# A change to a kernel

A Trainium2 kernel in raw Bass for eight cores. Each change is traced through the code before it is run; then its result is given, and at the end why.

## The inputs

From the reference program:

~~~python
D_MODEL = 1024
BATCH = 1
SEQ = 2048
DEPTH = 2
DEC_BATCH = 8
DEC_SEQ = 8
PAST_LEN = 8192
PAGE_SIZE = 128
SB_HEADS = 8
SB_HEAD_DIM = 64
SB_WIDTH = SB_HEADS * SB_HEAD_DIM
SB_BLOCK = 128
SB_BIAS_INIT = -6.0
GDN_HEADS = 4
GDN_DK = 128
GDN_DV = 128
GDN_QK_WIDTH = GDN_HEADS * GDN_DK
GDN_V_WIDTH = GDN_HEADS * GDN_DV
GDN_QKV_WIDTH = 2 * GDN_QK_WIDTH + GDN_V_WIDTH
GDN_CONV = 4
GDN_CHUNK = 64
SC_WIDTH = D_MODEL
SC_CONV = 3
AB_IN_COLS = 4 * SB_WIDTH + GDN_QKV_WIDTH + GDN_V_WIDTH + 2 * GDN_HEADS
AB_MIX_WIDTH = SB_WIDTH + GDN_V_WIDTH
L_AB = (DEPTH + 1) // 2
L_C = DEPTH // 2
NORM_EPS = 1e-6
kernel_name = "stickbreak_gdn_shortconv_hybrid_step"
_drawn_inputs = setup_inputs
def setup_inputs(seed: int = 0) -> dict:
    key = jax.random.key(seed)
    ks = jax.random.split(key, 24)
    f32 = jnp.float32
    n_pages = PAST_LEN // PAGE_SIZE
    n_used = DEC_BATCH * n_pages
    n_pool = n_used + max(1, n_used // 4)
    page_table = jax.random.permutation(ks[0], n_pool)[:n_used].reshape(DEC_BATCH, n_pages).astype(jnp.int32)
    dt = jnp.exp(jax.random.uniform(ks[1], (L_AB, GDN_HEADS), f32, np.log(1e-3), np.log(1e-1)))
    return {
        "x_prompt": jax.random.normal(ks[2], (BATCH, SEQ, D_MODEL), f32),
        "x_sample": jax.random.normal(ks[3], (DEC_BATCH, DEC_SEQ, D_MODEL), f32),
        "cache_sb_k": jax.random.normal(ks[4], (L_AB, n_pool, PAGE_SIZE, SB_HEADS, SB_HEAD_DIM), f32),
        "cache_sb_v": jax.random.normal(ks[5], (L_AB, n_pool, PAGE_SIZE, SB_HEADS, SB_HEAD_DIM), f32),
        "state_gdn": jax.random.normal(ks[6], (L_AB, DEC_BATCH, GDN_HEADS, GDN_DK, GDN_DV), f32) * GDN_DK ** -0.5,
        "state_gdn_conv": jax.random.normal(ks[7], (L_AB, DEC_BATCH, GDN_CONV - 1, GDN_QKV_WIDTH), f32),
        "state_sconv": jax.random.normal(ks[8], (L_C, DEC_BATCH, SC_CONV - 1, SC_WIDTH), f32),
        "page_table": page_table,
        "norm_w": 1.0 + 0.02 * jax.random.normal(ks[9], (DEPTH, D_MODEL), f32),
        "ab_w_in": jax.random.normal(ks[10], (L_AB, D_MODEL, AB_IN_COLS), f32) * D_MODEL ** -0.5,
        "ab_sb_bias": SB_BIAS_INIT + 0.5 * jax.random.normal(ks[19], (L_AB, SB_HEADS), f32),
        "ab_conv_w": jax.random.normal(ks[11], (L_AB, GDN_CONV, GDN_QKV_WIDTH), f32) * GDN_CONV ** -0.5,
        "ab_a_log": jnp.log(jax.random.uniform(ks[12], (L_AB, GDN_HEADS), f32, 1.0, 16.0)),
        "ab_dt_bias": dt + jnp.log(-jnp.expm1(-dt)),
        "ab_out_norm_w": 1.0 + 0.02 * jax.random.normal(ks[13], (L_AB, GDN_DV), f32),
        "ab_w_out": jax.random.normal(ks[14], (L_AB, AB_MIX_WIDTH, D_MODEL), f32) * AB_MIX_WIDTH ** -0.5,
        "sc_w_in": jax.random.normal(ks[15], (L_C, D_MODEL, 4 * SC_WIDTH), f32) * D_MODEL ** -0.5,
        "sc_conv_w": jax.random.normal(ks[16], (L_C, SC_CONV, SC_WIDTH), f32) * SC_CONV ** -0.5,
        "sc_w_out": jax.random.normal(ks[17], (L_C, SC_WIDTH, D_MODEL), f32) * SC_WIDTH ** -0.5,
        "final_norm_w": 1.0 + 0.02 * jax.random.normal(ks[18], (D_MODEL,), f32),
    }
def setup_inputs(seed=0):
    import zlib
    import numpy as np
    out = dict(_drawn_inputs(seed))
    spreads = {}
    factors = {'ab_sb_bias': 36.608,
     'ab_out_norm_w': 5.01,
     'final_norm_w': 8.407,
     'cache_sb_k': 8.0,
     'cache_sb_v': 8.0}
    for name, (base, spread) in spreads.items():
        noise = np.random.default_rng([zlib.crc32(name.encode()), seed]).standard_normal(out[name].shape)
        drawn = base * np.exp(spread * noise) if base else spread * noise
        out[name] = jnp.asarray(drawn.astype(out[name].dtype))
    for name, factor in factors.items():
        out[name] = (out[name] * factor).astype(out[name].dtype)
    return out
~~~

## The kernel

This version passes the check below. Parts that the changes do not touch are left out, as marked.

~~~python
from contextlib import ExitStack
import numpy as np
import concourse.bass as bass
from concourse import mybir
F32 = mybir.dt.float32
F32R = mybir.dt.float32r
I32 = mybir.dt.int32
ACT = mybir.ActivationFunctionType
ALU = mybir.AluOpType
P = 128
D = 1024
KC = D // P
NCORE = 8
SEQ = 2048
OWN = SEQ // NCORE
TS = 8
# ... lines 17 to 19 left out
WQ = OWN + HALO
# ... lines 21 to 30 left out
GW = 412
# ... lines 32 to 54 left out
def rows_and_split(nc, name, src, w_dram, w_rows_dram, xh, xl, rstd, raw, dst, stored, next_w):
    NX, NB, NRAW = 2, 4, 4
    H = VB // 2
    NG = SEQ // P
    groups = [slice(n * P, (n + 1) * P) for n in range(NG - 1)] + [slice((NG - 1) * P, T)]
    widths = [g.stop - g.start for g in groups]
    W = widths[-1]
    chunks = [(j * P, 0) for j in range(NG)] + [(T - P, P - TS)]
    NJ = len(chunks)
    batches = [range(0, 4), range(4, 8), range(8, 12), range(12, 15), range(15, 16)]
    batch_of = [b for b, r in enumerate(batches) for _ in r]
    with Stage(nc, name) as st:
        x = st.sb("x", [P, NX, KC, W])
        sq = st.sb("sq", [P, KC, W])
        total = st.sb("total", [P, 2, W])
        w = st.sb("w", [P, KC])
        mean, eps = st.sb("mean", [P, P]), st.sb("eps", [P, 1])
        factor = st.sb("factor", [P, NJ])
        raw_more = st.sb("raw_more", [P, VB])
        hi, lo = (st.sb(s, [P, KC, VB], F32R) for s in ("hi", "lo"))
        out = st.sb("out", [P, 2, VB])
        ss, st_ = st.psum("ss", [P, 2, 512]), st.psum("st", [P, 2, 512])
        acc = st.psum("acc", [P, NB, 512])
        w_in, const_set = st.sem("w_in"), st.sem("const_set")
        x_in = [st.sem(f"x_in{b}") for b in range(NX)]
        raw_in = [st.sem(f"raw_in{b}") for b in range(NRAW)]
        w_rounded, reduced = st.sem("w_rounded"), st.sem("reduced")
        w_split = [st.sem(f"w_split_{s}") for s in ("dve", "pool")]
        squared, row_summed, row_logs, row_set = (st.sem(s) for s in ("squared", "row_summed", "row_logs", "row_set"))
        summed, logged, factor_set = st.sem("summed"), st.sem("logged"), st.sem("factor_set")
        rounded, split_off = st.sem("rounded"), st.sem("split_off")
        product, act_out, dve_out = st.sem("product"), st.sem("act_out"), st.sem("dve_out")
        block = st.block()
        is_split = lambda c: (w_split[c % 2], c // 2 + 1)
        raws = [raw[:, n * VB:(n + 1) * VB] for n in range(NRAW - 1)] + [raw_more[:]]
        @block.sync
        def _(sp):
            def load_x(n):
                if n >= NX:
                    sp.wait_ge(split_off, (n - NX + 1) * KC)
                    sp.wait_ge(squared, n - NX + 1)
                sp.dma_start(x[:, n % NX, :, 0:widths[n]], by_chunk(src)[:, :, groups[n]]).then_inc(x_in[n % NX], 16)
            def load_weights(c):
                if c >= NRAW:
                    sp.wait_ge(*is_split(c - NRAW))
                sp.dma_start(raws[c % NRAW], w_rows_dram[:, c]).then_inc(raw_in[c % NRAW], 16)
            load_x(0)
            sp.dma_start(w[:], w_dram).then_inc(w_in, 16)
            for c in range(4):
                load_weights(c)
# ... lines 105 to 113 stand in the diff
                    for n in range(2):
                        next_w.load(sp, n)
                t0, skip = chunks[j]
                sp.wait_ge(act_out, j + 1)
                sp.wait_ge(dve_out, j + 1)
                sp.dma_start(dst[t0 + skip:t0 + P], out[skip:, j % 2]).then_inc(stored[j % 2], 16)
            for b in range(2):
                sp.wait_ge(stored[b], 16 * ((NJ + 1 - b) // 2))
        def subtract_weights(eng, c):
            eng.wait_ge(w_rounded, c + 1)
            eng.tensor_tensor(lo[:, c], raws[c % NRAW], hi[:, c].bitcast(F32), ALU.subtract).then_inc(w_split[c % 2], 1)
        @block.gpsimd
        def _(pool):
            def reduce(n):
                pool.wait_ge(squared, n + 1)
                if n >= 2:
                    pool.wait_ge(summed, n - 1)
                for half in (4, 2):
                    pool.tensor_tensor(sq[:, 0:half, 0:widths[n]], sq[:, 0:half, 0:widths[n]],
                                       sq[:, half:2 * half, 0:widths[n]], ALU.add)
                    pool.drain()
                pool.tensor_tensor(total[:, n % 2, 0:widths[n]], sq[:, 0, 0:widths[n]], sq[:, 1, 0:widths[n]], ALU.add
                                   ).then_inc(reduced, 1)
            subtract_weights(pool, 1)
            subtract_weights(pool, 3)
            reduce(0)
            subtract_weights(pool, 5)
            subtract_weights(pool, 7)
            for n in range(1, NG):
                reduce(n)
        def out_ready(eng, j, half):
            eng.wait_ge(product, j * 2 + half + 1)
            if j >= 2:
                eng.wait_ge(stored[j % 2], j // 2 * 16)
            return out[:, j % 2, half * H:(half + 1) * H], acc[:, (j * 2 + half) % NB, 0:H]
        @block.scalar
        def _(act):
            nc.scalar.preload_act_table_set("natural_log_exp_and_others")
            act.wait_ge(const_set, 2)
            def square(n):
                if n >= 1:
                    act.wait_ge(reduced, n)
                nc.scalar.activation(sq[:, :, 0:widths[n]], x[:, n % NX, :, 0:widths[n]], ACT.Square).then_inc(squared, 1)
# ... lines 157 to 159 left out
            def round_x(n):
                act.wait_ge(x_in[n % NX], n // NX * 16 + 16)
                for c in range(KC):
                    nc.scalar.activation(xh[:, c, groups[n]], x[:, n % NX, c, 0:widths[n]], ACT.Copy, scale=w[:, c:c + 1]
                                         ).then_inc(rounded, 1)
            def factors(j):
                act.wait_ge(summed, min(j, NG - 1) + 1)
# ... lines 167 to 169 left out
                nc.scalar.activation(f, f, ACT.Exp, scale=-0.5).then_inc(factor_set, 1)
            def row(b):
                r = rstd[:, groups[batches[b][0]].start:groups[batches[b][-1]].stop]
                act.wait_ge(row_summed, batches[b][-1] + 1)
                nc.scalar.activation(r, ss[:, b % 2, 0:r.shape[-1]], ACT.Ln, bias=eps[:, 0:1]).then_inc(row_logs, 1)
                act.wait_ge(row_logs, b + 1)
                nc.scalar.activation(r, r, ACT.Exp, scale=-0.5).then_inc(row_set, 1)
# ... lines 177 to 187 left out
            for j in range(NJ):
                if j + 2 < NG:
# ... lines 190 to 194 left out
                nc.scalar.activation(o, i, ACT.Copy, scale=factor[:, j:j + 1]).then_inc(act_out, 1)
                if j < NG and j == batches[batch_of[j]][-1]:
                    row(batch_of[j])
                if j == NG - 4:
# ... lines 199 to 201 left out
        def _(pe):
            pe.wait_ge(const_set, 2)
            def sums(n):
                pe.wait_ge(reduced, n + 1)
                b = batch_of[n]
                at = groups[n].start - groups[batches[b][0]].start
                if b >= 2 and n == batches[b][0]:
                    pe.wait_ge(row_logs, b - 1)
                pe.matmul(ss[:, b % 2, at:at + widths[n]], mean[:], total[:, n % 2, 0:widths[n]], start=True, stop=True,
                          skip_group_check=True).then_inc(row_summed, 1)
                if n >= 2:
                    pe.wait_ge(logged, n - 1)
                mm = pe.matmul(st_[:, n % 2, 0:1], total[:, n % 2, 0:P], mean[:, 0:1], start=True, stop=True)
                if n == NG - 1:
                    pe.wait_ge(logged, n)
                    mm = pe.matmul(st_[:, (n + 1) % 2, 0:1], total[:, n % 2, TS:], mean[:, 0:1], start=True, stop=True)
                mm.then_inc(summed, 1)
            for j in range(NJ):
                toks = slice(chunks[j][0], chunks[j][0] + P)
                for half in range(2):
# ... lines 222 to 225 left out
                    for c in range(KC):
                        if half == 0:
                            pe.wait_ge(split_off, min(j * KC + c + 1, NG * KC))
# ... lines 229 to 234 left out
                if j < NG:
                    sums(j)
        @block.vector
        def _(dve):
            dve.memset(eps[:], EPS).then_inc(const_set, 1)
            dve.memset(mean[:], 1.0 / D).then_inc(const_set, 1)
            def subtract_x(n):
                for c in range(KC):
                    dve.wait_ge(rounded, n * KC + c + 1)
                    dve.scalar_tensor_tensor(xl[:, c, groups[n]], x[:, n % NX, c, 0:widths[n]], w[:, c:c + 1],
                                             xh[:, c, groups[n]].bitcast(F32), ALU.mult, ALU.subtract).then_inc(split_off, 1)
# ... lines 246 to 252 left out
            for j in range(NJ):
                if j + 2 < NG:
# ... lines 255 to 258 left out
                if j == NG - 4:
                    next_w.subtract(dve, 0)
def three_products(pe, out, w_hi, w_lo, x_hi, x_lo, x_split=None, order=range(KC)):
    for n, c in enumerate(order):
# ... lines 263 to 268 left out
class Weights:
# ... lines 270 to 290 left out
        if n >= self.splits:
            eng.wait_ge(*self.used(n - self.splits))
        copy = eng.copy if eng is self.nc.scalar else eng.tensor_copy
        copy(self.hi[n % self.splits], self.raw[n % self.raws]).then_inc(self.rounded, 1)
    def subtract(self, eng, n):
        eng.wait_ge(self.rounded, n + 1)
        eng.tensor_tensor(self.lo[n % self.splits], self.raw[n % self.raws],
                          self.hi[n % self.splits].bitcast(F32), ALU.subtract).then_inc(self.ready, 1)
    def product(self, pe, out, n, xh, xl, cols, x_split=None, order=range(KC)):
        b = n % self.splits
        return three_products(pe, out, lambda c: self.hi[b][:, c], lambda c: self.lo[b][:, c],
                              lambda c: xh[:, c, cols], lambda c: xl[:, c, cols], x_split, order)
def convolve(dve, parts, w, taps):
    for i in range(taps):
        for y, x in parts:
            v = x[:, i:i + y.shape[-1]]
            if i == 0:
                ins = dve.tensor_scalar(y, v, w[:, 0:1], None, ALU.mult)
            else:
                ins = dve.scalar_tensor_tensor(y, v, w[:, i:i + 1], y, ALU.mult, ALU.add)
        if i < taps - 1:
            dve.drain()
    return ins
GDN_PLAN = [x for h in range(GH) for x in ((h, OWN_WINDOW, P ** -0.5), (GH + h, CTX, 1.0), (2 * GH + h, CTX, None))]
def project(nc, name, blocks, par_dram, xh, xl, rstd, w, tail_dram, tail_stored):
    H = GDN_TAPS - 1
    NPAR = H + GDN_TAPS
    NBLK, NB, NS, AHEAD = len(blocks), 6, 4, 3
    wide = lambda n: len(blocks[n][1]) > 1
    kind = lambda n: blocks[n][2]
    conv = [n for n in range(NBLK) if kind(n) in ("qk", "v")]
    normed = [n for n in range(NBLK) if kind(n) == "qk"]
    silu = [n for n in range(NBLK) if kind(n) != "plain"]
    nth = lambda of, n: of.index(n) + 1
    same = lambda n: [m for m in range(NBLK) if wide(m) == wide(n)]
    items = [(n, g) for n, b in enumerate(blocks) for g in b[1]]
    first_item = [min(k for k, (m, _) in enumerate(items) if m == n) for n in range(NBLK)] + [len(items)]
    cols = [slice(b[1][0].start, b[1][-1].stop) for b in blocks]
# ... lines 329 to 334 stand in the diff
        for n in range(1, AHEAD):
            w.add_split(*(st.sb(f"{s}{n}", [P, KC, P], F32R)[:] for s in ("w_hi", "w_lo")))
        x = st.sb("x", [P, H + T])
        xs = st.sb("xs", [P, H + TS])
        y_wide, y_short = st.sb("y_wide", [P, 2, T]), st.sb("y_short", [P, NS, WIN])
        sq, root = st.sb("sq", [P, 2, GW]), st.sb("root", [P, 2, GW])
        par = st.sb("par", [P, len(conv), NPAR])
        tail = st.sb("tail", [P, len(conv), 2 * H])
        ones, eps = st.sb("ones", [P, P]), st.sb("eps", [P, 1])
        acc = st.psum("acc", [P, NB, 512])
        ss = st.psum("ss", [P, 2, 512])
        const_set, par_in = st.sem("const_set"), st.sem("par_in")
        convolved, activated = st.sem("convolved"), st.sem("activated")
        squared, summed, logs = st.sem("squared"), st.sem("summed"), st.sem("logs")
        root_set, scaled = st.sem("root_set"), st.sem("scaled")
        tail_out = st.sem("tail_out")
        wide_stored = [st.sem(f"wide_stored{b}") for b in range(2)]
        short_stored = [st.sem(f"short_stored{b}") for b in range(NS)]
        block = st.block()
        def buffer(n):
            at = same(n).index(n)
            b, of = (y_wide, wide_stored) if wide(n) else (y_short, short_stored)
            return b[:, at % len(of), 0:width[n]], of[at % len(of)], at // len(of) * 16
        @block.sync
        def _(sp):
            def store(n):
                y, stored, _ = buffer(n)
                sp.dma_start(blocks[n][3], y).then_inc(stored, 16)
            sp.dma_start(par[:], par_dram).then_inc(par_in, 16)
            for n in range(2, AHEAD):
                w.load(sp, n)
            for n in range(NBLK + 4):
                if n + AHEAD < NBLK:
                    w.load(sp, n + AHEAD)
                if 1 <= n <= NBLK:
                    if kind(n - 1) == "plain":
                        sp.wait_ge(copied, first_item[n])
                        store(n - 1)
                    elif kind(n - 1) != "qk":
                        sp.wait_ge(activated, nth(silu, n - 1))
                        store(n - 1)
                if n - 3 in normed:
                    sp.wait_ge(scaled, sums_before[n - 3] + len(blocks[n - 3][1]))
                    store(n - 3)
            sp.wait_ge(tail_out, len(conv))
            sp.dma_start(tail_dram, tail[:]).then_inc(tail_stored, 16)
            sp.wait_ge(tail_stored, 16)
            for n in range(NBLK):
                if n not in [m for m in range(NBLK) for l in same(m) if l > m and buffer(l)[1] is buffer(m)[1]]:
                    _, stored, before = buffer(n)
                    sp.wait_ge(stored, before + 16)
# ... lines 386 to 399 stand in the diff
                    if k >= NB:
# ... lines 401 to 408 stand in the diff
            def square(n, m):
                k, g = sums_before[n] + m, parts(n)[m]
                y, _, _ = buffer(n)
                if k >= 2:
# ... lines 413 to 418 stand in the diff
                    act.wait_ge(summed, k + 1)
                    if k >= 2:
                        act.wait_ge(scaled, k - 1)
                    nc.scalar.activation(r, ss[:, k % 2, 0:g.stop - g.start], ACT.Ln, bias=eps[:, 0:1]).then_inc(logs, 1)
                    if m + 2 < len(parts(n)):
                        square(n, m + 2)
                    act.wait_ge(logs, k + 1)
                    nc.scalar.activation(r, r, ACT.Exp, scale=-0.5).then_inc(root_set, 1)
# ... lines 427 to 436 stand in the diff
                        act.wait_ge(convolved, nth(conv, n))
                    else:
                        act.wait_ge(copied, first_item[n + 1])
                    nc.scalar.activation(y, y, ACT.Silu).then_inc(activated, 1)
                if n in normed:
                    act.wait_ge(activated, nth(silu, n))
                    for m in range(min(2, len(parts(n)))):
                        square(n, m)
        @block.vector
        def _(dve):
            dve.memset(ones[:], 1.0).then_inc(const_set, 1)
            dve.memset(eps[:], EPS).then_inc(const_set, 1)
            dve.memset(x[:, 0:H], 0.0)
            for n in range(1, AHEAD):
                w.subtract(dve, n)
            dve.wait_ge(par_in, 16)
            def free(n):
                _, stored, before = buffer(n)
                if before:
                    dve.wait_ge(stored, before)
            def copy(n, k, to):
                g = items[k][1]
                at = g.start - cols[n].start
# ... lines 460 to 471 stand in the diff
                y, _, _ = buffer(n)
                if n not in conv:
# ... lines 474 to 479 stand in the diff
                    i = blocks[n][4]
                    prompt, taps = width[n] - TS, par[:, i, H:]
                    early = parts(n)[-1].start
# ... lines 483 to 495 stand in the diff
                    dve.tensor_copy(tail[:, i, 0:H], x[:, prompt:prompt + H])
                    dve.tensor_copy(tail[:, i, H:], xs[:, TS:]).then_inc(tail_out, 1)
# ... lines 498 to 505 stand in the diff
        ident=k == q,
        suffix=-1.0 * (k >= q),
        suffix0=-1.0 * ((k >= q) | (k == 0)),
        earlier=k < q,
        not_earlier=-1e30 * (k >= q),
        upto=k <= q,
        later=-1e30 * (k > q),
        from_here=1e30 * (q >= k),
    )
    assert list(mats) == CONST
    return np.stack([m.astype(np.float32) for m in mats.values()], 1)
CONST = ["ident", "suffix", "suffix0", "earlier", "not_earlier", "upto", "later", "from_here"]
def join_halves():
    k, c = np.arange(P)[:, None], np.arange(P // 2)[None, :]
    return -1.0 * (k // 32 == 1 - c // 32).astype(np.float32)
def prompt_attention(nc, name, k_dram, vb_dram, win_dram, bias_dram, consts, held, const_dram, mix):
    NPAIR, KB = SBH // 2, P - 1
    NFULL = (SEQ - 1) // KB
    REST = SEQ - 1 - NFULL * KB
    NB = NFULL + 1
    PART = 4
    N = NPAIR * NB
    STEPS = [(i, b) for g in range(0, NPAIR, 2) for b in reversed(range(NB)) for i in (g, g + 1)]
    with Stage(nc, name) as st:
        q_raw, q = (st.sb(s, [P, NPAIR, WQ]) for s in ("q_raw", "q"))
        k = st.sb("k", [P, NPAIR, NB, P])
        v = st.sb("v", [P, NPAIR, NB, P])
        gate, o = (st.sb(s, [P, NPAIR, WQ]) for s in ("gate", "o"))
        bias, bias_lo, bias_pair = (st.sb(s, [P, SBH]) for s in ("bias", "bias_lo", "bias_pair"))
        bias_hi = st.sb("bias_hi", [P, SBH], F32R)
        bias_rows = st.sb("bias_rows", [P, NPAIR, WQ], F32R)
        ones = st.sb("ones", [P, WQ])
        is_key = st.sb("is_key", [P, P], F32R)
        ident, suffix, earlier, masked = (consts[s] for s in ("ident", "suffix0", "earlier", "not_earlier"))
        total = st.sb("total", [1, 2, 2, WQ])
        t, sp, a = (st.sb(s, [P, n, 2, WQ]) for s, n in (("t", 2), ("sp", 3), ("a", 3)))
        z = st.psum("z", [P, 3, 2, 512])
        out = st.psum("out", [P, 2, 512])
# ... lines 544 to 547 left out
        q_scaled, scores, exps, logs = (st.sem(s) for s in ("q_scaled", "scores", "exps", "logs"))
# ... lines 549 to 551 left out
        FIRST = NFULL - PART
        SPLIT = 113
        def where(s):
            i, b = STEPS[s]
            at = b * KB - WIN0
            c, d = max(0, at + 1) // 2 * 2, min(WQ, max(0, at + KB))
            return i, b, (P if b < NFULL else REST + 1), c, d, c - at + 1
        totals_by = lambda s: sum(b < NFULL for _, b in STEPS[:s])
        def load_keys(eng, i, late):
# ... lines 561 to 563 left out
            blocks = slice(FIRST, NFULL) if late else slice(0, FIRST)
            eng.dma_start(k[:, i, blocks, 1:], k_dram[rows, blocks.start * KB:blocks.stop * KB].rearrange("d (b k) -> d b k", k=KB)
                          ).then_inc(k_in[i][int(not late)], 16)
        def load_values(eng, i, late):
# ... lines 568 to 574 left out
            for at, to in ((1, SPLIT), (SPLIT, P)):
                eng.dma_start(v[at:to, i, 0], vb_dram[at - 1:to - 1, cols]).then_inc(v_in[i][1], 16)
# ... lines 577 to 663 left out
        def _(act):
# ... lines 665 to 667 left out
            nc.scalar.preload_act_table_set("natural_log_exp_and_others")
# ... lines 669 to 674 left out
            for s in range(N + 1):
                if s < N:
# ... lines 677 to 683 left out
                    nc.scalar.activation(t_s, t_s, ACT.Ln, bias=1.0).then_inc(logs, 1)
# ... lines 685 to 687 left out
        def _(dve):
            dve.memset(bias_rows[:].bitcast(F32), 0.0)
            dve.memset(is_key[:].bitcast(F32), 0.0)
            dve.memset(ones[:], 1.0)
# ... lines 692 to 694 left out
            for at in (0, SBD):
                r = slice(at, at + 2)
                dve.tensor_copy(bias_hi[r], bias[r])
                dve.tensor_copy(is_key[r, 1:], ones[r, 0:KB])
                dve.drain()
                dve.tensor_tensor(bias_lo[r], bias[r], bias_hi[r].bitcast(F32), ALU.subtract)
                dve.drain()
                dve.tensor_scalar(bias_lo[r], bias_lo[r], ident[r, at + 1:at + 2], None, ALU.mult)
                dve.drain()
                dve.scalar_tensor_tensor(bias_pair[r], bias_hi[r].bitcast(F32), ident[r, at:at + 1], bias_lo[r], ALU.mult, ALU.add)
                dve.drain()
                for i in range(NPAIR):
                    h = 2 * i + at // SBD
                    dve.tensor_scalar(bias_rows[r, i], ones[r], bias_pair[r, h:h + 1], None, ALU.mult)
            dve.drain()
            dve.sem_inc(const_set, 1)
            def scale(i):
                dve.wait_ge(q_in[i], 16)
                dve.tensor_scalar(q[:, i], q_raw[:, i], SBD ** -0.5, None, ALU.mult).then_inc(q_scaled, 1)
# ... lines 714 to 717 left out
            scale(0)
            scale(1)
            dve.wait_ge(zeros_set, 1)
            for s in range(N):
                i, b, rows, c, d, m = where(s)
                if s == NB:
                    scale(2)
                    scale(3)
# ... lines 726 to 734 left out
                dve.wait_ge(logs, s + 1)
# ... lines 736 to 757 left out
BLK = 32
PER = P // BLK
HALF = P // 2
def gdn_and_pages(nc, name, kv_dram, q_dram, vb_dram, win_dram, rate_dram, out_w_dram, consts, same_block_dram, state_dram,
# ... lines 762 to 766 left out
    ALL = NCH + 1
    FIRST_OUT = WIN0 // P
    GROUP = P // (H * PER)
    NGROUP = NCH // GROUP
# ... lines 771 to 775 left out
    before = lambda j, n=1: ORDER[ORDER.index(j) - n] if ORDER.index(j) >= n else None
    out_before = lambda j: outs[outs.index(j) - 1] if outs.index(j) else None
    NP = 4
# ... lines 779 to 783 left out
    W = NP * HQ
    HALF_Q, VH = HQ // 2, SBW // 2
# ... lines 786 to 788 left out
    for i, j in enumerate(ORDER):
# ... lines 790 to 805 left out
    for i, j in enumerate(ORDER):
# ... lines 807 to 816 left out
    def count(*steps):
        own = [x for x in STEPS if x[0] in steps]
        return {x: n + 1 for n, x in enumerate(own)}
# ... lines 820 to 822 left out
    at_pe = count("decay", "out_decay", "scores", "turn_k", "turn_v", "half32", "join32", "half64", "join64", "turn_out", *R)
    at_act = count("decay", "out_decay", "turn_k", "turn_v", "half64", "v_new0", "v_new1", "norm_out")
    at_dve = count("scores", "half32", "join32", "join64", "old0", "old1", "update0", "update1", "turn_out")
# ... lines 826 to 828 left out
    blocks, solved, solved_t = (nc.dram_tensor(f"{name}_{s}", (NGROUP * P, BLK * BLK), F32, kind="Internal").ap()
                                for s in ("blocks", "solved", "solved_t"))
# ... lines 831 to 838 left out
    with Stage(nc, name) as st:
# ... lines 840 to 848 left out
        ss, rstd = (st.sb(s, [P, H]) for s in ("ss", "rstd"))
        ones, eps = st.sb("ones", [P, P]), st.sb("eps", [P, 1])
# ... lines 851 to 883 left out
        L, M = ([st.psum(f"{s}{n}", [P, H, P]) for n in range(2)] for s in "LM")
# ... lines 885 to 898 left out
        squares, roots_log, roots = st.sem("squares"), st.sem("roots_log"), st.sem("roots")
# ... lines 900 to 904 left out
        new_scored, new_abs, new_exp, new_logs, new_plus, new_carried, new_weights, new_used = (
            st.sem(f"new_{s}") for s in ("scored", "abs", "exp", "logs", "plus", "carried", "weights", "used"))
        page_scored, biased, z_turned = st.sem("page_scored"), st.sem("biased"), st.sem("z_turned")
        absolute, shrunk, logs = st.sem("absolute"), st.sem("shrunk"), st.sem("logs")
        plus, summed, carried, weights, used = (st.sem(s) for s in ("plus", "summed", "carried", "weights", "used"))
# ... lines 910 to 923 left out
        def parts(t):
            return t.rearrange("p h (n s) -> p h n s", s=BLK)
        @block.sync
        def _(sp):
# ... lines 928 to 950 left out
            def store_blocks(j):
# ... lines 952 to 955 left out
                for d in range(PER):
                    at = slice(d * BLK, (d + 1) * BLK)
                    sp.dma_start(block_rows(blocks, j, d), m[at, j, :, block_columns(d)]).then_inc(block_stored[j // GROUP], 16)
            def load_blocks(n):
                sp.wait_ge(block_stored[n], 16 * GROUP * PER)
                sp.dma_start(blk[:, n].rearrange("p i c -> p (i c)"), blocks[n * P:(n + 1) * P]).then_inc(block_in[n], 16)
# ... lines 962 to 966 left out
            def load_y(j):
# ... lines 968 to 971 left out
                for d in range(PER):
                    at = slice(d * BLK, (d + 1) * BLK)
                    to = slice(d // 2 * BLK, (d // 2 + 1) * BLK)
                    if d % 2:
                        sp.dma_start(y2[at, b, :, to], block_rows(solved_t, j, d)).then_inc(y_in[b], 16)
                    else:
                        sp.dma_start(y[at, b, :, at], block_rows(solved_t, j, d)).then_inc(y_in[b], 16)
                        sp.dma_start(yt32[BLK - d // 2 * BLK:2 * BLK - d // 2 * BLK, b, :, at], block_rows(solved, j, d)).then_inc(y_in[b], 16)
# ... lines 980 to 1012 left out
            for i, j in enumerate(ORDER):
# ... lines 1014 to 1029 left out
        def _(pool):
            def gather(x):
# ... lines 1032 to 1036 left out
                for p in range(NP):
                    at = index[:, x * NP + p:x * NP + p + 1]
                    pool.indirect_dma_start(kvp[b][:, p], None, pool_dram, bass.IndirectOffsetOnAxis(ap=at, axis=0)
# ... lines 1040 to 1050 left out
            def solve_on(n):
                for c in left[:n]:
# ... lines 1053 to 1058 left out
                    ins = pool.tensor_tensor(inv[:, 0:c + 1, c + 1:BLK], inv[:, 0:c + 1, c + 1:BLK], t_, ALU.subtract)
# ... lines 1060 to 1075 left out
        def _(pe):
# ... lines 1077 to 1080 left out
            sums = lambda b: L[b][:].rearrange("p h c -> p (h c)")[:, 0:ALL * H]
            pe.matmul(sums(0), consts["upto"][:], g[:].rearrange("p j h -> p (j h)"), start=True, stop=True)
            pe.matmul(sums(1), ones[:], g[:].rearrange("p j h -> p (j h)"), start=True, stop=True).then_inc(gc_summed, 1)
# ... lines 1084 to 1099 left out
            def new_scores():
                pe.wait_ge(proj_in, 16 * 3)
                pe.wait_ge(ready, 1)
                pe.matmul(z[0:TS, 0:HQ], ones[0:1, 0:TS], bias_row[:].rearrange("a h q -> a (h q)"), start=True,
# ... lines 1104 to 1136 left out
            def page_carry(x):
                pe.wait_ge(plus, x + 1)
                pe.matmul(z, suffix[:], sp_[:], start=False, stop=True, skip_group_check=True)
                pe.wait_ge(summed, x + 1)
                pe.matmul(z, minus[:], acc[:], start=False, stop=True, skip_group_check=True).then_inc(carried, 1)
            def page_apply(x):
                pe.wait_ge(weights, x + 1)
                for p in range(NP):
                    for n in range(2):
                        at, of = (p % 2 * 2 + n) * HALF_Q, page_at(p).start + n * HALF_Q
                        mm = pe.matmul(O[at:at + HALF_Q], a[:, x % 2, of:of + HALF_Q], vp[x % NBUF][:, p, n * VH:(n + 1) * VH],
# ... lines 1148 to 1157 left out
            for step, j in STEPS:
# ... lines 1159 to 1177 left out
                last = before(j)
# ... lines 1179 to 1199 left out
                elif step == "turn_k":
                    if j == SAMPLE:
                        dve("scores", ORDER[-1])
                    else:
                        pe.wait_ge(kv_in[slot(j)], loads_of(j))
                        act("turn_v" if last == SAMPLE else "half64", last)
# ... lines 1206 to 1209 left out
                elif step == "half32":
                    pe.wait_ge(y_in[j % 3], (j // 3 + 1) * 16 * 6)
                    if j:
                        dve("join64", last)
# ... lines 1214 to 1232 left out
                elif step in ("old0", "old1"):
                    if last not in (None, SAMPLE):
                        dve(f"update{n}", last)
                    if last is not None and has_out(last):
                        act("norm_out", last)
                    mm = each(L[n][:, 0:2], keys(j)[:, half], its_state(j)[:, half])
                elif step in ("v_new0", "v_new1"):
# ... lines 1240 to 1244 left out
                    if last is not None and has_out(last):
                        dve("turn_out", last)
# ... lines 1247 to 1265 left out
        def _(act):
            act.dma_start(vn[:], vb_dram[SEQ:, 0:SBW]).then_inc(proj_in, 16)
            act.dma_start(bias[:], bias_dram).then_inc(bias_in, 16)
            for c in range(NC):
                for half in range(2):
                    at = c * 2 * C2 + half * C2
                    act.dma_start(bias_rows[at:at + C2], bias_rows_dram[c * C2:(c + 1) * C2]).then_inc(bias_in, 16)
            nc.scalar.preload_act_table_set("natural_log_exp_and_others")
# ... lines 1274 to 1276 left out
            nc.scalar.activation(beta[:], beta[:], ACT.Exp, scale=-1.0)
# ... lines 1278 to 1281 left out
            nc.scalar.activation(log_beta[:], log_beta[:], ACT.Exp, scale=-1.0)
            nc.scalar.activation(tmp[:], tmp[:], ACT.Exp, scale=-1.0).then_inc(log2, 1)
# ... lines 1284 to 1293 left out
            def new_logarithm():
# ... lines 1295 to 1298 left out
                nc.scalar.activation(new_t, new_t, ACT.Exp, scale=-1.0).then_inc(new_exp, 1)
# ... lines 1300 to 1311 left out
            def logarithm(x):
# ... lines 1313 to 1316 left out
                nc.scalar.activation(t[:], t[:], ACT.Exp, scale=-1.0).then_inc(shrunk, 1)
                act.wait_ge(shrunk, x + 1)
                nc.scalar.activation(t[:], t[:], ACT.Ln, bias=1.0).then_inc(logs, 1)
# ... lines 1320 to 1327 left out
            for step, j in STEPS:
# ... lines 1329 to 1342 left out
                b, back, last = two(j), before(j, 2), before(j)
                own, win = out_columns(j) if has_out(j) else (None, None)
                if step == "decay":
# ... lines 1346 to 1348 left out
                    for h in heads:
                        ins = nc.scalar.activation(dec[:, b, h], (X, L[0])[b][:, h], ACT.Exp, scale=-1.0,
# ... lines 1351 to 1358 left out
                elif step == "turn_k":
# ... lines 1360 to 1366 left out
                    for h in heads:
                        ins = nc.scalar.activation(kd[:, b, h], B[:, h], ACT.Copy, scale=to_last[:, j, h:h + 1])
                elif step == "turn_v":
# ... lines 1370 to 1372 left out
                    for h in heads:
                        ins = nc.scalar.activation(vb[:, b, h], B[:, h], ACT.Copy, scale=beta[:, j, h:h + 1])
                elif step == "half64":
                    pe("half64", j)
                    nc.scalar.copy(yt64[0:HALF], B[0:HALF, :, 0:HALF])
                    ins = nc.scalar.activation(r64[0:HALF], X[0:HALF, :, 0:HALF], ACT.Copy, scale=-1.0)
# ... lines 1379 to 1382 left out
                elif step == "norm_out":
# ... lines 1384 to 1388 left out
                    for h in heads:
                        ins = nc.scalar.activation(on[rows_, h], L[h // 2][rows_, h % 2], ACT.Square, accum_out=ss[rows_, h:h + 1])
                    ins.then_inc(squares, 1)
                    act.wait_ge(squares, done)
                    nc.scalar.activation(ss[rows_], ss[rows_], ACT.Ln, scale=1.0 / P, bias=eps[rows_, 0:1]).then_inc(roots_log, 1)
                    act.wait_ge(roots_log, done)
                    nc.scalar.activation(rstd[rows_], ss[rows_], ACT.Exp, scale=-0.5).then_inc(roots, 1)
                    act.wait_ge(roots, done)
                    for h in heads:
                        ins = nc.scalar.activation(on[rows_, h], L[h // 2][rows_, h % 2], ACT.Copy, scale=rstd[rows_, h:h + 1])
# ... lines 1399 to 1402 left out
        def _(dve):
            tt = dve.tensor_tensor
            dve.memset(ones[:], 1.0)
            dve.memset(eps[:], EPS)
            for s in (state[:, 0], ba[:, NCH], ss[:], x_[:], s_x[:], qb[:], carry_in[:]):
# ... lines 1408 to 1432 left out
            dve.scalar_tensor_tensor(log_beta[:], ba[:, :, 0:H], 0.0, log_beta[:], ALU.min, ALU.subtract)
# ... lines 1434 to 1443 left out
            sums = lambda b: L[b][:].rearrange("p h c -> p (h c)")[:, 0:ALL * H]
            flat = lambda s: s[:].rearrange("p j h -> p (j h)")
            dve.tensor_copy(flat(gc), sums(0))
            dve.tensor_copy(flat(eg_last), sums(1))
            dve.drain()
            tt(gcb[:], gc[:], log_beta[:], ALU.add)
            tt(to_last[:], eg_last[:], gc[:], ALU.subtract)
# ... lines 1451 to 1461 left out
            for hh in range(2):
                r = slice(hh * SBD, (hh + 1) * SBD)
                for half in range(2):
                    at = half * C2 + hh * TS
                    dve.tensor_scalar(qb[r, :, half, at:at + TS], qn[r], SBD ** -0.5, None, ALU.mult)
# ... lines 1467 to 1481 left out
            def sum_later(x):
                dve.wait_ge(logs, x + 1)
# ... lines 1484 to 1491 left out
                ins.then_inc(summed, 1)
# ... lines 1493 to 1501 left out
            def eliminate(inv, low, size, c):
# ... lines 1503 to 1507 left out
                ins = tt(inv[:, 0:c + 1, c + 1:size], inv[:, 0:c + 1, c + 1:size], t_, ALU.subtract)
                dve.drain()
                return ins
            def score(j):
# ... lines 1512 to 1521 left out
                tt(parts(m[:, j])[:, :, 0:PER:PER - 1], parts(kk[:, :, HALF:]), parts(dec[:, b, :, HALF:]), ALU.mult
                   ).then_inc(dve_step, 1)
            left = list(range(BLK - 1))
            for step, j in STEPS:
# ... lines 1526 to 1531 left out
                elif step == "next_w":
                    next_w.subtract(dve, j)
# ... lines 1534 to 1556 left out
                elif step == "join32":
                    pe("join32", j)
                    ins = tt(second(its_y(j)), parts(X[:, :, 0:HALF]), parts(y2[:, j % 3]), ALU.add)
# ... lines 1560 to 1585 left out
def finish(nc, name, mix_dram, gate, w, x_dram, par_dram, norm1_dram, norm2_dram, y_dram, tail_dram,
# ... lines 1587 to 1589 left out
    NB = 6
    OUT0, SC, OUT1, NW = 0, KC, 5 * KC, 6 * KC
    AHEAD = 2
    with Stage(nc, name) as st:
# ... lines 1594 to 1599 left out
        h0, h1, h2, xn, sq = (full(s) for s in ("h0", "h1", "h2", "xn", "sq"))
# ... lines 1601 to 1611 left out
        ss = st.psum("ss", [P, 2, 512])
        const_set, params_in, mix_in, h0_in = (st.sem(s) for s in ("const_set", "params_in", "mix_in", "h0_in"))
        mix_rounded, mix_split = st.sem("mix_rounded"), st.sem("mix_split")
        added, squared, summed, rstd_log, rstd_set = (st.sem(s) for s in (
            "added", "squared", "summed", "rstd_log", "rstd_set"))
# ... lines 1617 to 1647 left out
        def _(pe):
# ... lines 1649 to 1654 left out
            def sums(i, c):
                pe.wait_ge(squared, i * KC + c + 1)
                pe.matmul(ss[:, i, 0:WIN], mean[:], sq[:, c], start=(c == 0), stop=(c == KC - 1)).then_inc(summed, 1)
            for i, (first, hi, lo, split) in enumerate(((OUT0, mix_hi, mix_lo, mix_split), (OUT1, y_hi, y_lo, y_split))):
                for c in range(KC):
                    multiply(first + c, hi, lo, split if c == 0 else None)
                    if c >= 2:
                        sums(i, c - 2)
                sums(i, KC - 2)
                sums(i, KC - 1)
# ... lines 1665 to 1668 left out
        def _(act):
# ... lines 1670 to 1674 left out
            for n in range(1, AHEAD):
                w.round(act, n)
            def ahead(n):
                if n + AHEAD < NW:
                    w.round(act, n + AHEAD)
            def root(i):
                for c in range(KC):
# ... lines 1682 to 1684 left out
                    if i:
                        act.wait_ge(summed, c + 1)
                    nc.scalar.activation(sq[:, c], h[:, c], ACT.Square).then_inc(squared, 1)
                act.wait_ge(summed, (i + 1) * KC)
                nc.scalar.activation(rstd[:, i], ss[:, i, 0:WIN], ACT.Ln, bias=eps[:, 0:1]).then_inc(rstd_log, 1)
                act.wait_ge(rstd_log, i + 1)
                nc.scalar.activation(rstd[:, i], rstd[:, i], ACT.Exp, scale=-0.5).then_inc(rstd_set, 1)
            root(0)
# ... lines 1693 to 1715 left out
            root(1)
        @block.vector
        def _(dve):
# ... lines 1719 to 1723 left out
            for n, c in enumerate(MIX_ORDER):
                dve.wait_ge(mix_rounded, n + 1)
                dve.tensor_tensor(mix_lo[:, c], mixed(c), mix_hi[:, c].bitcast(F32), ALU.subtract).then_inc(mix_split, 1)
            for n in range(1, AHEAD):
                w.subtract(dve, n)
            dve.wait_ge(params_in, 48)
            dve.wait_ge(h0_in, 16)
            def ahead(n):
                if n + AHEAD < NW:
                    w.subtract(dve, n + AHEAD)
# ... lines 1734 to 1738 left out
            def scale(i):
                dve.wait_ge(rstd_set, i + 1)
                for c in range(KC):
                    dve.scalar_tensor_tensor(xn[:, c], (h1, h2)[i][:, c], norm_w[:, i, c:c + 1], rstd[:, i],
                                             ALU.mult, ALU.mult).then_inc(scaled, 1)
            for c in range(KC):
                add(0, c)
            scale(0)
            for c in range(KC):
                dve.wait_ge(xn_rounded, c + 1)
                dve.tensor_tensor(xn_lo[:, c], xn[:, c], xn_hi[:, c].bitcast(F32), ALU.subtract).then_inc(xn_split, 1)
            def split_y(j):
                dve.wait_ge(y_rounded, j + 1)
                dve.tensor_tensor(y_lo[:, j], y[:, j % 2], y_hi[:, j].bitcast(F32), ALU.subtract).then_inc(y_split, 1)
# ... lines 1753 to 1782 left out
            scale(1)
def hybrid_step(nc, i, o, tmp):
# ... lines 1785 to 1790 left out
    with ExitStack() as early:
# ... lines 1792 to 1803 left out
        blocks = []
        for h in range(GH):
            between = (window(Q0 + 2 * h), window(Q0 + 2 * h + 1)) if h < 2 else (window(GZ0 + 2 * h - 4), window(GZ0 + 2 * h - 3))
            blocks += [delta(1, h), between[0], plain(h), between[1], delta(2, h), delta(0, h)]
        blocks += [window(Z0 + n) for n in range(SBW // P)]
        w = Weights(nc, [b[0] for b in blocks], raw_tiles, [hi], [lo], pw_loaded, pw_rounded, pw_ready)
        rows_and_split(nc, "rows", i["x"], i["norm_w0"], i["w_rows"], xh, xl, rstd, raw, o["vb"], vb_stored, w)
        project(nc, "proj", blocks, i["par_gdn"], xh, xl, rstd, w, o["tail_gdn"], tail_stored)
    with nc.sbuf_tensor("consts", [P, len(CONST), P], F32) as held:
        consts = {s: held[:, n] for n, s in enumerate(CONST)}
# ... lines 1814 to 1836 left out
def kernel(x_prompt, x_sample, cache_sb_k, cache_sb_v, state_gdn, state_gdn_conv, state_sconv, page_table,
# ... lines 1838 to 1901 left out
    sp, ss = tails("tail_sc", list(range(KC)))
    return (y_p, y_s, k_p, v_p, k_s, v_s, c(results[-1]["new_state"][0])[None, None],
            np.stack([r["new_state"][1] for r in results])[None], gp, gs, sp, ss)
~~~

## The check

Each version is built for the chip and then run in the instruction-level simulator with its race detector on. The run must end, and the outputs must be finite and agree with the reference within bounds. A version can fail by a data race, a semaphore race, a deadlock, NaN or inf, wrong values, a read of memory that it has not written, or a refusal by the build. The simulator fills memory that was never written with NaN and refuses most reads of bytes that still belong to an earlier tile.

## Change 1, to the kernel above

~~~diff
--- before.py
+++ after.py
@@ -105,9 +105,10 @@
             load_x(1)
             for c in range(4, KC):
                 load_weights(c)
+            load_x(2)
             for j in range(NJ):
-                if j + 2 < NG:
-                    load_x(j + 2)
+                if j + 3 < NG:
+                    load_x(j + 3)
                 if j == 2:
                     for c in range(KC):
                         sp.wait_ge(*is_split(c))
@@ -329,6 +330,11 @@
     width = [c.stop - c.start for c in cols]
     parts = lambda n: [slice(g.start - cols[n].start, g.stop - cols[n].start) for g in blocks[n][1]]
     sums_before = {n: sum(len(blocks[m][1]) for m in normed if m < n) for n in normed}
+    def sums_behind(n, m):
+        if n - 2 not in normed:
+            return []
+        count, last = len(blocks[n - 2][1]), len(blocks[n][1]) - 1
+        return [g for g in range(count) if min(g + 1, last) == m]
     with Stage(nc, name) as st:
         product, copied = st.sem("product"), st.sem("copied")
         w.used = lambda n: (product, first_item[n + 1])
@@ -386,14 +392,13 @@
         @block.tensor
         def _(pe):
             pe.wait_ge(const_set, 2)
-            def sums(n):
-                for m, g in enumerate(parts(n)):
-                    k = sums_before[n] + m
-                    pe.wait_ge(squared, k + 1)
-                    if k >= 2:
-                        pe.wait_ge(logs, k - 1)
-                    pe.matmul(ss[:, k % 2, 0:g.stop - g.start], ones[:], sq[:, k % 2, 0:g.stop - g.start],
-                              start=True, stop=True).then_inc(summed, 1)
+            def sum_of(n, m):
+                k, g = sums_before[n] + m, parts(n)[m]
+                pe.wait_ge(squared, k + 1)
+                if k >= 2:
+                    pe.wait_ge(logs, k - 1)
+                pe.matmul(ss[:, k % 2, 0:g.stop - g.start], ones[:], sq[:, k % 2, 0:g.stop - g.start],
+                          start=True, stop=True).then_inc(summed, 1)
             for n in range(NBLK):
                 pe.wait_ge(w.ready, n + 1)
                 for k in range(first_item[n], first_item[n + 1]):
@@ -401,8 +406,8 @@
                         pe.wait_ge(copied, k - NB + 1)
                     g = items[k][1]
                     w.product(pe, acc[:, k % NB, 0:g.stop - g.start], n, xh, xl, g).then_inc(product, 1)
-                if n - 2 in normed:
-                    sums(n - 2)
+                    for m in sums_behind(n, k - first_item[n]):
+                        sum_of(n - 2, m)
         @block.scalar
         def _(act):
             act.wait_ge(const_set, 2)
@@ -413,6 +418,7 @@
                     act.wait_ge(summed, k - 1)
                 nc.scalar.activation(sq[:, k % 2, 0:g.stop - g.start], y[:, g], ACT.Square).then_inc(squared, 1)
             def roots(n):
+                nc.scalar.preload_act_table_set("natural_log_exp_and_others")
                 for m, g in enumerate(parts(n)):
                     k = sums_before[n] + m
                     r = root[:, k % 2, 0:g.stop - g.start]
@@ -427,10 +433,10 @@
             for n in range(1, AHEAD):
                 w.round(act, n)
             for n in range(NBLK):
+                if n - 2 in normed:
+                    roots(n - 2)
                 if n + AHEAD < NBLK:
                     w.round(act, n + AHEAD)
-                if n - 2 in normed:
-                    roots(n - 2)
                 if n in silu:
                     y, _, _ = buffer(n)
                     if n in conv:
@@ -460,12 +466,12 @@
                 dve.wait_ge(product, k + 1)
                 dve.tensor_tensor(to[:, at:at + g.stop - g.start], acc[:, k % NB, 0:g.stop - g.start], rstd[:, g], ALU.mult
                                   ).then_inc(copied, 1)
-            def scale(n):
-                y, _, _ = buffer(n)
-                for m, g in enumerate(parts(n)):
-                    k = sums_before[n] + m
+            def scale_behind(n, m):
+                for at in sums_behind(n, m):
+                    y, _, _ = buffer(n - 2)
+                    k, g = sums_before[n - 2] + at, parts(n - 2)[at]
                     dve.wait_ge(root_set, k + 1)
-                    dve.scalar_tensor_tensor(y[:, g], y[:, g], blocks[n][5], root[:, k % 2, 0:g.stop - g.start],
+                    dve.scalar_tensor_tensor(y[:, g], y[:, g], blocks[n - 2][5], root[:, k % 2, 0:g.stop - g.start],
                                              ALU.mult, ALU.mult).then_inc(scaled, 1)
             for n in range(NBLK):
                 ks = range(first_item[n], first_item[n + 1])
@@ -474,6 +480,7 @@
                     free(n)
                     for k in ks:
                         copy(n, k, y)
+                        scale_behind(n, k - ks[0])
                     if n + AHEAD < NBLK:
                         w.subtract(dve, n + AHEAD)
                 else:
@@ -483,13 +490,12 @@
                     dve.tensor_copy(xs[:, 0:H], par[:, i, 0:H])
                     for k in ks[:-1]:
                         copy(n, k, x[:, H:])
+                        scale_behind(n, k - ks[0])
                     free(n)
                     if early:
                         dve.drain()
                         convolve(dve, [(y[:, 0:early], x[:, 0:H + early])], taps, GDN_TAPS)
                     copy(n, ks[-1], x[:, H:])
-                    if n + AHEAD < NBLK:
-                        w.subtract(dve, n + AHEAD)
                     dve.drain()
                     dve.tensor_copy(xs[:, H:], x[:, H + prompt:H + prompt + TS])
                     dve.drain()
@@ -498,8 +504,9 @@
                     convolve(dve, [(y[:, early:prompt], x[:, early:H + prompt]), (y[:, prompt:prompt + TS], xs)],
                              taps, GDN_TAPS).then_inc(convolved, 1)
                     dve.drain()
-                if n - 2 in normed:
-                    scale(n - 2)
+                    scale_behind(n, len(ks) - 1)
+                    if n + AHEAD < NBLK:
+                        w.subtract(dve, n + AHEAD)
 def constants():
     k, q = np.arange(P)[:, None], np.arange(P)[None, :]
     mats = dict(
~~~

### Trace

1. The hunks, in order.
   - `rows_and_split`, sync queue: `load_x(2)` goes before the `j` loop, and the loop issues `load_x(j + 3)`. Touches `x`, `x_in`, `split_off`, `squared`.
   - `project`: new helper `sums_behind(n, m)`.
   - PE: `sums(n)` becomes `sum_of(n, m)`, called after each product item. Touches `ss`, `sq`, `squared`, `logs`, `summed`.
   - ACT: a table preload in `roots`, and `roots(n - 2)` moves ahead of `w.round(n + AHEAD)`.
   - DVE: `scale` becomes `scale_behind`, interleaved with `copy`. The conv branch's `w.subtract` moves to its end. Touches `root_set`, `scaled`, `rounded`, `ready`.

2. Loads of x. NG = 2048/128 = 16. The calls are now 0, 1, 2, then 3 (j=0) to 15 (j=12): each once. `load_x(2)` waits for `split_off` 8 and `squared` 1; `load_x(3)` for 16 and 2; `load_x(15)` for 14*8 = 112 and 14. These are the counts for group n-2, which held slot n%2, so no slot is overwritten early. `x_in[n % 2]` gains its next 16 only after the ACT and DVE reads of group n-2. ACT's `round_x(n-2)` wait is ahead of those reads, so each threshold is met by its own load.

3. Can the sync queue now block a store that its own wait needs? At trip j the load waits for group j+1's split and square. The ACT and DVE loops handle groups from `j + 2`, under `if j + 2 < NG`, so group j+1 belongs to trip j-1. The bodies at 190-194 and 255-258 are left out. Output j-1 at the latest needs `stored` of output j-3, already issued by sync at trip j-3. `square(j+1)` waits `reduced` j+1, whose reduction j waits `summed` j-1, that is PE's `sums(j-2)`. None needs the store at trip j. The weight loads 4..7 are all issued before `load_x(2)`, so the split waits at j=2 are unaffected.

4. Coverage of `sums_behind`. T = 2056 at GW = 412 gives 5 parts if the wide blocks cover it. With a wide follower `last` = 4: g=0 at m=1, 1 at 2, 2 at 3, 3 and 4 both at 4. A one-part follower has `last` = 0, so all g fall at m=0. A one-part source before a wide follower falls at m=1. Every g appears once, in increasing order.

5. Which blocks are involved? Per head: `delta(1,h)` (K, wide), window, `plain(h)`, window, `delta(2,h)` (V), `delta(0,h)` (Q, short). By `GDN_PLAN`, only K and Q have a scale, hence normed: blocks 0, 5, 6, 11, ..., 23. Their followers are 2, 7, 8, 13, ..., 25. With 24 + SBW/P blocks (SBW = 512 by the reference's width), NBLK = 28, and 25 is inside it. No follower is a conv block, so the calls in the conv branch are empty.

6. The PE/ACT exchange for K0 behind block 2, taken as wide. Items are 0-4, 5 and 6-10. ACT ends trip 0 with squares k=0,1.
   - PE does items 6 and 7, then sum k=0: `squared` 1 holds. `roots(0)` m=0 takes `summed` 1, does Ln, `square(0,2)` (needs `summed` 1), then Exp.
   - PE item 8, sum k=1, needs `squared` 2. Item 9, sum k=2, needs `squared` 3 and `logs` 1: both come from m=0.
   - Item 10, sum k=3, needs `squared` 4 and `logs` 2 from m=1; sum k=4 needs `squared` 5 and `logs` 3 from m=2.
   Each value is produced from an earlier sum. If block 2 were one part, the five sums run consecutively with the same waits.

7. Does DVE close a cycle? `roots` at k=2 waits `scaled` 1: DVE scales k=0 after copying item 7. At k=4 it waits `scaled` 3: scaling k=2 follows item 9's copy. DVE's scale waits `root_set` k+1, whose sum follows the product DVE has already copied. PE's item 10 waits `copied` 10-6+1 = 5, and item 11 waits 6. Neither depends on a scale that waits for that product. It closes.

8. Weight splits. There are three: `[hi]` plus `add_split` for n=1,2. `round(n+3)` waits `used(n)`, i.e. `product` at `first_item[n+1]`. With PE pausing mid-block for `squared` 3, a round ahead of `roots` would have blocked ACT on block n's last product. Is that so here? No: `roots(n - 2)` now precedes the round, supplying those squares first. DVE likewise runs its scales before `w.subtract(n+3)`, which waits `rounded` n+4. PE for block n uses `ready` n+1, made at trip n-3.

9. Conv branch: the subtract is gone between `copy(n, ks[-1], x[:, H:])` and `dve.drain()`. The drain itself remains directly after the copy, so the `xs` copy still reads completed data. The subtract now follows `convolved`; ACT's round for the same trip is issued before its wait on `convolved`, so no cycle. The non-conv branch keeps its single subtract; the new one is indented under `else`. `ready` still counts one per block.

10. Block 7 behind Q5. sums_before[5] = 5. ACT trip 6 does `square(6,1)`, k=7, waiting `summed` 6. PE issues sum k=5 after block 7's item; it needs `squared` 6 (from ACT trip 5) and `logs` 4. PE's weights for block 7 were rounded at trip 4. ACT then reaches `roots(5)` at trip 7 and raises `logs` to 6, which PE's k=7 in block 8 needs. It closes. The final one, Q23, is handled at n=25 by all three engines.

11. Memory. `ss[:, k % 2]` is one 2 KiB bank per slot. The sum for k waits for Ln of k-2, so PE and ACT do not meet in a bank; each sum is a single `start=True` matmul. `sq` slot reuse waits `summed` k-1. `root` slot reuse waits `scaled` k-1. The scale of y part g follows its square, because ACT's Exp depends on that sum. Blocks 0 and 2 use wide slots 0 and 1; 6 and 8 use 1 and 0. So a copy into y never meets the scale behind it.

12. Stores and loads. Sync stores normed n-3 after `scaled` reaches its full count; DVE scales it in trip n-1. `free(4)` needs K0's store, sync trip 3, dependent on DVE trip 2. `free(27)` shares a slot with 23, stored at sync trip 26 after DVE trip 25. The raw tile count is in omitted lines; even at two, load(n+3) needs only subtract(n+1), DVE trip n-2, which needs nothing from sync trip n or later.

13. The preload names a set holding Ln and Exp. The Trainium skill's "ScalarE: Activation LUTs" page says a missing function gives a wrong result silently, normally prevented by a load placed before each activation that needs one. Ln and Exp here match the preload; Silu comes after and needs another set. Silu and Exp already alternate in this stage, so the switch back is the same need as before. Square is listed among the cheap low-ULP functions, and the same set precedes Square in `rows_and_split`.

14. No fault found. The riskiest new access is PE's mid-block wait on `squared` in `sum_of`, closed by `roots(n - 2)` standing before `w.round(act, n + AHEAD)`. What remains open is the omitted bodies and how the repeated preload is lowered. The forecast is that the version passes.

Verdict before the run: it passes the check (chance of passing: 90 in 100).

### Result

The version passed the check. It also gave the right result on a Trainium2 chip.

## Why change 1 passed

A near version deadlocked:

~~~text
DeadlockException: Deadlock detected!
simulate(): machine quiescent with 25 timeline(s) still parked — deadlock:
  core 0 I-2088: parked on SemWait { wait: SyncWait { sync_type: semaphore, id: 118, ant_name: Some("proj_copied"), wait_mode: sem_ge_imm, wait_value: Some(11), wait_reg: None }, receive_overhead_ns: 0 }
  core 0 I-2447: parked on SemWait { wait: SyncWait { sync_type: semaphore, id: 123, ant_name: Some("proj_squared"), wait_mode: sem_ge_imm, wait_value: Some(3), wait_reg: None }, receive_overhead_ns: 12 }
[cut]
~~~

From that version to this one:

~~~diff
--- before.py
+++ after.py
@@ -434,8 +434,8 @@
                 w.round(act, n)
             for n in range(NBLK):
+                if n - 2 in normed:
+                    roots(n - 2)
                 if n + AHEAD < NBLK:
                     w.round(act, n + AHEAD)
-                if n - 2 in normed:
-                    roots(n - 2)
                 if n in silu:
                     y, _, _ = buffer(n)
@@ -497,6 +497,4 @@
                         convolve(dve, [(y[:, 0:early], x[:, 0:H + early])], taps, GDN_TAPS)
                     copy(n, ks[-1], x[:, H:])
-                    if n + AHEAD < NBLK:
-                        w.subtract(dve, n + AHEAD)
                     dve.drain()
                     dve.tensor_copy(xs[:, H:], x[:, H + prompt:H + prompt + TS])
@@ -508,4 +506,6 @@
                     dve.drain()
                     scale_behind(n, len(ks) - 1)
+                    if n + AHEAD < NBLK:
+                        w.subtract(dve, n + AHEAD)
 def constants():
     k, q = np.arange(P)[:, None], np.arange(P)[None, :]
~~~

The easiest place to break is the span of block 2 in `project`, where PE now mixes sums with products. Block 0 has items 0 to 4, block 1 item 5, block 2 items 6 to 10, so `first_item[3]` is 11. After item 9, ten products are done and `sum_of(0, 2)` waits for `squared` 3. ACT's trip 0 made only two squares; the third is `square(n, m + 2)` inside `roots(0)`.

In the near version `w.round(act, 5)` stood before `roots(0)`. With three splits it waits for `used(2)`, that is `product` 11, and PE gives the eleventh only after its sum. PE waits for ACT and ACT for PE. The message shows `proj_squared` parked at 3. `proj_copied` at 11 is likely sync's wait to store plain block 2, a victim. ACT's own park is cut; the printed order and `w.used` put it at `product` 11, before the third square that PE is shown waiting for.

Here `roots(n - 2)` comes first and supplies squares and `logs` in the order in which PE takes them. The rule comes from the code: an in-order queue may not wait for a block's last product before giving what PE needs inside that block. The moved `w.subtract` plays no part in this cycle; either move alone was not run.

The trace in hindsight. The forecast was right. Step 8 decided it: it named the mid-block wait for `squared` 3 and said a round ahead of `roots` "would have blocked ACT on block n's last product", which fits the near version's message. Step 6's item order agrees: ten products, then the sum that needs the third square. Step 3 rested on left-out loop bodies, step 4 on an unprinted block span, step 12 on an unprinted raw tile count. Step 13 guessed that Silu needs another set. The message's 11 fits step 4's five parts. The simulator pass settles the omitted waits for the checker, and the correct result on the chip covers the repeated preload there.

To carry over. When sums are interleaved with the products of a block, check each other engine's order: nothing that waits for that block's last product may stand before the work that supplies the sums inside it.
